# A change to a kernel

A Trainium2 kernel in raw Bass. Each change is traced through the code before it is run; then its result is given, and at the end why.

## The inputs

From the reference program:

~~~python
D_MODEL = 1024
BATCH = 1
SEQ = 2048
DEPTH = 1
ATTN_HEADS = 8
ATTN_KV_HEADS = 2
ATTN_HEAD_DIM = 64
ATTN_GROUP = ATTN_HEADS // ATTN_KV_HEADS
WINDOW = 128
ATTN_BLOCK = 128
ROT_DIM = ATTN_HEAD_DIM // 4
ROPE_THETA = 500000.0
ATTN_Q_WIDTH = ATTN_HEADS * ATTN_HEAD_DIM
ATTN_KV_WIDTH = ATTN_KV_HEADS * ATTN_HEAD_DIM
DN_HEADS = 4
DN_KEY_DIM = 128
DN_VAL_DIM = 128
DN_CONV = 4
DN_CHUNK = 64
DN_K_WIDTH = DN_HEADS * DN_KEY_DIM
DN_V_WIDTH = DN_HEADS * DN_VAL_DIM
DN_CONV_DIM = 2 * DN_K_WIDTH + DN_V_WIDTH
MIX_WIDTH = ATTN_Q_WIDTH + DN_V_WIDTH
FFN_HIDDEN = ((-(-8 * D_MODEL // 3) + 255) // 256) * 256
NORM_EPS = 1e-6
IN_SPLIT_SIZES = (ATTN_Q_WIDTH, ATTN_KV_WIDTH, ATTN_KV_WIDTH, DN_CONV_DIM,
                  DN_HEADS, DN_HEADS, DN_V_WIDTH, D_MODEL, D_MODEL)
IN_WIDTH = sum(IN_SPLIT_SIZES)
kernel_name = "hybrid_swa_sink_gdn_swiglu_adaln"
F32 = jnp.float32
_drawn_inputs = setup_inputs
def setup_inputs(seed: int = 0) -> dict:
    key = jax.random.key(seed)
    ks = jax.random.split(key, 24)
    D = D_MODEL
    def nrm(k, shape, fan_in):
        return jax.random.normal(k, shape, F32) * (fan_in ** -0.5)
    def gain(k, shape):
        return 1.0 + 0.02 * jax.random.normal(k, shape, F32)
    x = jax.random.normal(ks[0], (BATCH, SEQ, D), F32)
    c = jax.random.normal(ks[1], (BATCH, D), F32)
    offset = jax.random.randint(ks[2], (BATCH, 1), 0, 4096, dtype=jnp.int32)
    positions = offset + jnp.arange(SEQ, dtype=jnp.int32)[None, :]
    dt = jnp.exp(jax.random.uniform(ks[13], (DEPTH, DN_HEADS), F32,
                                    jnp.log(0.001), jnp.log(0.1)))
    return {
        "x": x,
        "c": c,
        "positions": positions,
        "ada_w": nrm(ks[3], (DEPTH, D, 6 * D), D),
        "ada_b": 0.01 * jax.random.normal(ks[4], (DEPTH, 6 * D), F32),
        "norm1_g": gain(ks[5], (DEPTH, D)),
        "w_in": nrm(ks[6], (DEPTH, D, IN_WIDTH), D),
        "conv_w": nrm(ks[7], (DEPTH, DN_CONV, 1, DN_CONV_DIM), DN_CONV),
        "q_norm_g": gain(ks[8], (DEPTH, ATTN_HEAD_DIM)),
        "k_norm_g": gain(ks[9], (DEPTH, ATTN_HEAD_DIM)),
        "sinks": 0.5 * jax.random.normal(ks[10], (DEPTH, ATTN_HEADS), F32),
        "a_log": jnp.log(jax.random.uniform(ks[11], (DEPTH, DN_HEADS), F32, 1.0, 16.0)),
        "dt_bias": dt + jnp.log(-jnp.expm1(-dt)),
        "dn_norm_g": gain(ks[12], (DEPTH, DN_VAL_DIM)),
        "w_branch": nrm(ks[14], (DEPTH, MIX_WIDTH, D), ATTN_Q_WIDTH),
        "w_out": nrm(ks[15], (DEPTH, D, D), D),
        "norm2_g": gain(ks[16], (DEPTH, D)),
        "w_gate_up": nrm(ks[17], (DEPTH, D, 2 * FFN_HIDDEN), D),
        "w_down": nrm(ks[18], (DEPTH, FFN_HIDDEN, D), FFN_HIDDEN),
    }
def setup_inputs(seed=0):
    import zlib
    import numpy as np
    out = dict(_drawn_inputs(seed))
    spreads = {}
    factors = {'ada_b': 3.852,
     'norm1_g': 6.297,
     'q_norm_g': 36.043,
     'k_norm_g': 33.046,
     'sinks': 200.0,
     'dn_norm_g': 22.564,
     'norm2_g': 15.323}
    for name, (base, spread) in spreads.items():
        noise = np.random.default_rng([zlib.crc32(name.encode()), seed]).standard_normal(out[name].shape)
        drawn = base * np.exp(spread * noise) if base else spread * noise
        out[name] = __import__('jax').numpy.asarray(drawn.astype(out[name].dtype))
    for name, factor in factors.items():
        out[name] = (out[name] * factor).astype(out[name].dtype)
    return out
~~~

## The kernel

This version passes the check below. Parts that the changes do not touch are left out, as marked.

~~~python
import concourse.bass as bass
from concourse import mybir
import numpy as np
P = 128
D = 1024
SEQ = 2048
HEADS, KV_HEADS, HEAD_DIM = 8, 2, 64
GROUP = HEADS // KV_HEADS
ROT = HEAD_DIM // 4
THETA = 500000.0
DN_HEADS, DN_DIM, TAPS = 4, 128, 4
FFN = 2816
EPS = 1e-6
KD = D // P
BLK = 512
# ... lines 16 to 18 left out
ATW = QKW + KV_HEADS * HEAD_DIM
DNT = 3 * DN_HEADS
NFT = FFN // P
FFN_GROUPS = ((0, 8), (8, 8), (16, 6))
HALO = TAPS - 1
PAIRS = tuple(i + GROUP * a for i in range(GROUP) for a in range(KV_HEADS))
BASE = 32
NBASE = P // BASE
NC = NT * DN_HEADS
GROUPS = P // 32
GCK = 32 + NC
C_DN = ATW
C_BA = C_DN + DNT * P
# ... lines 32 to 39 stand in the diff
U_BRANCH = U_GATE + 2 * KD
U_OUT = U_BRANCH + KD
# ... lines 42 to 48 stand in the diff
J_AT = J_DN + DNT
J_Z = J_AT + 2 * 3
J_GATE = J_Z + 4
J_BRANCH = J_GATE + 2 * KD
J_OUT = J_BRANCH + 2 * KD
J_FFN = J_OUT + 8
J_PER = J_FFN + 2 * NFT + 8 * len(FFN_GROUPS)
# ... lines 56 to 73 stand in the diff
        u, j = u + 2, j + 2
    for first, count in FFN_GROUPS:
        found.append((u, j, first, count))
        u += 2 * count + 8
        j += 2 * count + 8
    return found
def sequence():
# ... lines 81 to 87 stand in the diff
        units += [(U_Z + h, "bank") for h in range(DN_HEADS)]
        units += [(U_GATE + i, "bank") for i in range(2 * KD)] + [(U_BRANCH + i, "two banks") for i in range(KD)]
        units += [(U_OUT + i, "bank") for i in range(8)]
        if b < LAST:
            units += [(U_DN + c, "bank") for c in range(2)]
            banks += ["A"] * 2
        units += [(u, "bank") for u in range(U_FFN, U_PER)]
        for _, count in FFN_GROUPS:
            banks += ["A", "V"] * count + ["V"] * 8
    assert len(units) == NB * U_PER and len(banks) == NB * J_PER
    return units, banks
UNITS, BANKS = sequence()
def emptied(b, j, who):
    return BANKS[:b * J_PER + j].count(who)
def last_uses():
    found, j, halves = [], 0, 0
    for _, kind in UNITS:
        if kind == "half":
# ... lines 106 to 112 stand in the diff
ADA_FIRST, ADA_TURNS = 4, 12
ADA_PIECE = (2, 0, 3, 1) + tuple(range(4, 12))
ADA_ROWS = (0, 1, 2, 3, 8, 9)
ADA_SUMS = (4, 5, 6, 7, 10, 11)
# ... lines 117 to 123 stand in the diff
    def at(self, b, n):
        return b * self.per + (self.before + n)
def layer_program(nc, x, cond, pos, ada_w, ada_bc, g1, g2, qkg, sinks, a_log, dt_bias, conv_w,
                  dn_g, w_ba_cols, wstream, out):
# ... lines 128 to 132 left out
    def at(name, shape, dt, offset):
        t = nc.alloc_sbuf_tensor_at(name, shape, dt, offset=offset)
        return t, offset + -(-int(np.prod(shape[1:])) * size[dt] // 32) * 32
# ... lines 136 to 138 left out
    w_raw = [sb(f"w_raw{s}", [P, UW]) for s in range(RING)]
# ... lines 140 to 142 left out
    h_hi, o = at("h_hi", [P, KD, BLK], fp32r, zone1)
    h_lo, top[0] = at("h_lo", [P, KD, BLK], fp32r, o)
# ... lines 145 to 170 left out
    n_sqb = sb("n_sqb", [P, 2, BLK])
    n_acc = sb("n_acc", [P, BLK])
    gc_full, o = at("gc_full", [GCK, DN_HEADS, P], fp32, top[0] - 6144)
    gc_diag, _ = at("gc_diag", [GCK, DN_HEADS, P], fp32r, o)
# ... lines 175 to 191 left out
    t_sq, _ = at("t_sq", [P, 2 * DN_HEADS, P], fp32, place_s)
# ... lines 193 to 202 left out
    tmp_c, _ = at("tmp_c", [NBASE * NC, BASE * BASE // 4], fp32, o)
    inv_c, _ = at("inv_c", [NBASE * NC, BASE, BASE], fp32, zone5 + 18432)
    acc = [at(f"conv_acc{k}", [P, BLK], fp32, place_t + 2048 * k)[0] for k in range(2)]
    ba_sb, _ = at("ba_sb", [P, BLK], fp32, place_d)
    xs, o = at("xs", [P, KD, BLK], fp32, zone5)
    ada_buf += [at("ada_buf4", [P, KD, 512], fp32, zone5)[0]]
    nf, o = at("nf", [P, 2, BLK], fp32, o)
# ... lines 210 to 224 left out
    ident = sb("ident", [P, P])
    tri = sb("tri", [P, P])
    gtm = sb("gtm", [P, P])
    ones = sb("ones", [P, P])
    ident_r = sb("ident_r", [P, P], fp32r)
    w_ba = sb("w_ba", [P, KD, 32])
# ... lines 231 to 277 left out
    ang_r, o = at("ang_r", [P, NPOS, ROT // 2], fp32, o)
    park_nt, park_at, park_kd, park_vr, image_t, image_u = [
        nc.dram_tensor(f"scratch_{n}", (P, NC, P), fp32, kind="Internal").ap()
# ... lines 281 to 286 stand in the diff
        return gb[:, (j % 4) * 512:(j % 4) * 512 + 1024].rearrange("p (t n) -> p t n", t=NT)
    def m(i, heads=4):
        return mb[:, i * 512:i * 512 + heads * P].rearrange("p (h n) -> p h n", h=heads)
    def ada_bank(turn):
        return mb[:, ADA_BANK[turn] * 512:ADA_BANK[turn] * 512 + 512]
    def ada_total(turn):
        return ada_sum[:, turn % 3, :] if turn < 8 else ada_late[:, turn % 2, :]
    def halves(old):
        return mb[:, 0:1024].rearrange("p (b w n) -> p b w n", b=2, w=4)[:, :, 2 * old:2 * old + 2, :]
    def by_parity(ap):
        return ap.rearrange("p (a b) n -> p b a n", b=2)
    def heads_of(t):
        return slice(t * DN_HEADS, (t + 1) * DN_HEADS)
# ... lines 300 to 305 left out
    def over_heads(ap, n=4):
        return ap.unsqueeze(2).to_broadcast([P, n, P])
    def each_head(ap, n=4):
# ... lines 309 to 315 stand in the diff
    half_done = sig("half_done", HALVES, HALVES)
    a_evac, v_evac = nc.alloc_semaphore("a_evac"), nc.alloc_semaphore("v_evac")
# ... lines 318 to 324 stand in the diff
    x1_out, x1_done = sig("x1_out", KD), sig("x1_done", KD)
    stored = sig("stored", 64, 64)
    ba_evac, ba_turned = sig("ba_evac", 1), sig("ba_turned", 1)
    g_exp, g_add, g_abs, g_y1, g_ln, g_ready, g_sums, g_cp, g_diff, g_all = [
        sig(f"s_g_{s}", 1) for s in ("exp", "add", "abs", "y1", "ln", "ready", "sums", "cp", "diff", "all")]
    gc_rows, gc_spread, gc_high, gc_ready = [sig(s, 1) for s in ("gc_rows", "gc_spread", "gc_high", "gc_ready")]
    at_squared, at_ssq, at_rstd, qk_ready, qk_turned, qT_ready = [
        sig(s, NT) for s in ("at_squared", "at_ssq", "at_rstd", "qk_ready", "qk_turned", "qT_ready")]
    scores, own_copied = [sig(s, 2 * NT) for s in ("scores", "own_copied")]
    maxed, exped, probs_ready = [sig(s, 2 * NT) for s in ("maxed", "exped", "probs_ready")]
    probs_turned, probsT_ready = sig("probs_turned", 2 * NT), sig("probsT_ready", 2 * NT)
    attn_out, attn_saved = sig("attn_out", NT), sig("attn_saved", NT)
    tok_turned, d_sq, d_ssq, d_root, vr_ready, kd_ready, masked, gram, decays, f_ready, q_decayed = [
        sig(s, NT) for s in ("tok_turned", "d_sq", "d_ssq", "d_root", "vr_ready", "kd_ready", "masked", "gram", "decays",
# ... lines 339 to 347 left out
        sig(s, NT) for s in ("x_prod", "x_ready", "y_prod", "t_merged", "ks_prod", "r_ready", "x2_prod", "x2_ready",
                             "up_prod", "u_merged")]
    z_prod, v_ready, kv_prod, s_ready = (sig("z_prod", NT), sig("v_ready", NT), sig("kv_prod", NT), sig("s_ready", NT, 1))
    o_sq, o_ssq, o_rstd, o_ready, o_turned, dn_saved = [
        sig(s, NT) for s in ("o_sq", "o_ssq", "o_rstd", "o_ready", "o_turned", "dn_saved")]
# ... lines 353 to 355 left out
    consts_in, cond_in, pool_set, pos_in, picks_set, picks_summed, w_ba_in = [
        nc.alloc_semaphore(s) for s in ("consts_in", "cond_in", "pool_set", "pos_in", "picks_set", "picks_summed", "w_ba_in")]
    ada_in = [nc.alloc_semaphore(f"ada_in{k}") for k in range(5)]
    c_silu, ada_rows, ada_kept, ada_done, ada_prod, ada_read, ang_done, sin_done, nea_exp = [
        nc.alloc_semaphore(s) for s in ("c_silu", "ada_rows", "ada_kept", "ada_done", "ada_prod", "ada_read", "ang_done",
                                        "sin_done", "nea_exp")]
    zeroed = nc.alloc_semaphore("zeroed")
    ada_half = [nc.alloc_semaphore(f"ada_half{k}") for k in range(4)]
    x_half = nc.alloc_semaphore("x_half")
    alone = nc.alloc_semaphore("alone")
    N_CONSTS, N_COND = 6, 4
    def wait_alone(eng, signal, value):
        eng.wait_ge(signal.sem, value)
        eng.sem_inc(alone, 1)
    x_t = x.rearrange("b k p n -> b p k n")
    out_t = out.rearrange("b k p n -> b p k n")
    with nc.Block() as block:
        @block.sync
        def _(sp):
            for s in (w_ready, full, half_done, silu_done, stored, s_ready):
# ... lines 376 to 380 left out
            first_half, last_half = slice(0, 4), slice(4, 8)
            def load_piece(turn):
                k = ADA_BUFFER[turn]
                sp.dma_start(ada_buf[k][:, first_half, :], ada_w[ADA_PIECE[turn]][:, first_half, :]
# ... lines 385 to 404 stand in the diff
                    sp.wait_ge(ada_rows, ADA_ROWS.index(former[-1]) + 1)
                elif former:
                    sp.wait_ge(ada_done, ADA_SUMS.index(former[-1]) + 1)
# ... lines 408 to 412 left out
            for dst, src in ((gains, qkg), (taps, conv_w), (dng, dn_g)):
                sp.dma_start(dst[:], src).then_inc(consts_in, 16)
            for dst, src in ((snk, sinks), (al, a_log), (dtb, dt_bias)):
                sp.dma_start(dst[:, :], src.to_broadcast([P, src.shape[1]])).then_inc(consts_in, 16)
# ... lines 417 to 461 left out
            for b in range(NB):
                for u in range(U_PER):
# ... lines 464 to 488 left out
                    if u == U_OUT + 5:
                        sp.wait_ge(full.sem, full.at(b, J_OUT))
# ... lines 491 to 506 left out
        def _(pool):
# ... lines 508 to 563 left out
        def _(act):
            act.wait_ge(cond_in, 16 * N_COND)
            act.activation(cs[:, :], cs[:, :], ACT.Silu).then_inc(c_silu, 1)
            def unit_used(b, u):
                g = b * U_PER + u
                if g >= 0:
                    which, n = LAST_USE[g]
# ... lines 571 to 588 stand in the diff
                               ).then_inc(n_high.sem, 1)
            def store_tiles(b, c):
                part = slice(2 * c, 2 * c + 2)
# ... lines 592 to 594 left out
            act.activation(ident_r[:, :], ident[:, :], ACT.Copy)
# ... lines 596 to 608 left out
                    act.wait_ge(x_loaded.sem, 16)
                norm_squares(0, -1, k, xs[:, k, :])
            act.wait_ge(ang_done, 2)
# ... lines 612 to 623 stand in the diff
            for k in range(4, KD):
                norm_high(0, -1, 0, k, h_hi)
            def constants():
                act.wait_ge(consts_in, 16 * N_CONSTS)
                act.activation(nea[:, :], al[:, :], ACT.Exp).then_inc(nea_exp, 1)
            def channel_out(b, c):
# ... lines 630 to 637 stand in the diff
                sums = mb[:, 512:512 + 32].rearrange("p (a t h) -> p a t h", a=2, t=NT)
# ... lines 639 to 645 stand in the diff
                        constants()
                    if c:
                        act.wait_ge(conv_done.sem, conv_done.at(b, c))
# ... lines 649 to 668 left out
                def token_out(c):
                    j = J_AT + 2 * c
                    act.wait_ge(full.sem, full.at(b, j + 2))
                    act.activation(proj[:, :, c * 256:c * 256 + 256], pair(j), ACT.Copy).then_inc(a_evac, 2)
                def z_out(h):
                    act.wait_ge(full.sem, full.at(b, J_Z + h + 1))
                    act.activation(z_act[:, h, :], bank(J_Z + h), ACT.Silu).then_inc(a_evac, 1)
                def squares(t):
                    act.activation(at_sq[:, :], proj[:, t, 0:QKW], ACT.Square).then_inc(at_squared.sem, 1)
                def features(t):
                    act.wait_ge(tok_turned.sem, tok_turned.at(b, t + 1))
                    act.activation(t_sq[:, 0:4, :], m(0), ACT.Square)
                    act.activation(t_sq[:, 4:8, :], m(1), ACT.Square).then_inc(d_sq.sem, 1)
# ... lines 682 to 739 left out
                def begin_inverse():
# ... lines 741 to 745 left out
                    act.activation(flat[:, 0:BASE * BASE:BASE + 1], ones[0:NBASE * NC, 0:BASE], ACT.Copy).then_inc(begun.sem, 1)
# ... lines 747 to 753 left out
                def gate_out(i):
                    act.wait_ge(full.sem, full.at(b, J_GATE + i + 1))
                    act.activation(gates[:, i, :], bank(J_GATE + i), ACT.Copy).then_inc(a_evac, 1)
# ... lines 757 to 769 left out
                def out_squares(t):
                    act.wait_ge(kv_prod.sem, kv_prod.at(b, t + 1))
                    act.activation(lc_v[:, :, :], m(3), ACT.Square).then_inc(o_sq.sem, 1)
# ... lines 773 to 868 left out
                for gi, (u0, j0, f0, count) in enumerate(ffn_places(b)):
                    for f in range(count + 1):
                        if f < count:
                            split(b, u0 + 2 * f + 2)
                            split(b, u0 + 2 * f + 3)
                            act.wait_ge(full.sem, full.at(b, j0 + 2 * f + 1))
                            act.activation(hs[f % 2][:, :], bank(j0 + 2 * f), ACT.Silu).then_inc(a_evac, 1)
                        if f:
                            if f == 1 and gi:
                                act.wait_ge(full.sem, full.at(b, j0))
# ... lines 879 to 887 left out
        def _(dve):
# ... lines 889 to 894 left out
            def modulation(turn):
# ... lines 896 to 898 left out
                dve.tensor_tensor(dst, ada_bank(turn)[:, 0:4], cbias[:, v, half * 4:half * 4 + 4], ALU.add).then_inc(ada_read, 1)
                if v % 3 == 1:
                    dve.drain()
                    dve.tensor_scalar(dst, dst, 1.0, None, ALU.add)
# ... lines 903 to 905 left out
            def ada_sums(turn):
# ... lines 907 to 909 left out
                for k in range(KD):
                    if k == 0:
                        last = dve.tensor_scalar(total, buf[:, k, :], cs[:, 0:1], None, ALU.mult)
                    else:
                        dve.drain()
# ... lines 915 to 921 stand in the diff
                dve.tensor_tensor(w_lo[s][:, :], w_raw[s][:, :], w_hi[s][:, :].bitcast(fp32), ALU.subtract
                                  ).then_inc(w_ready.sem, 1)
# ... lines 924 to 930 stand in the diff
            def norm_scale(b, which, mod, k, x_tile):
                if k == 0:
                    dve.wait_ge(n_spread.sem, n_spread.at(b, which + 1))
                dve.drain()
                root = mb[:, 0:512] if mod else mb[:, 512:1024]
                dve.scalar_tensor_tensor(nf[:, k % 2, :], root, mod_a[:, mod, k:k + 1], x_tile,
                                         ALU.mult, ALU.mult).then_inc(n_scaled.sem, 1)
            def norm_low(b, which, mod, k, hi, lo):
                dve.wait_ge(n_high.sem, n_high.at(b, KD * which + k + 1))
                dve.scalar_tensor_tensor(lo[:, k, :], nf[:, k % 2, :], mod_b[:, mod, k:k + 1],
                                         hi[:, k, :].bitcast(fp32), ALU.add, ALU.subtract).then_inc(n_ready.sem, 1)
            dve.wait_ge(pool_set, 1)
            dve.memset(g_wide[:, :], 0.0)
            dve.tensor_reduce(gather8[:, :], ident[:, :].rearrange("p (q c) -> p c q", c=32)[:, 0:2 * DN_HEADS, :], AX.X, ALU.add)
# ... lines 945 to 948 left out
            dve.tensor_tensor(of_tile[:, 0, :], of_tile[:, 0, :], of_tile[:, 1, :], ALU.add).then_inc(picks_summed, 1)
            dve.wait_ge(cond_in, 16 * N_COND)
            dve.wait_ge(c_silu, 1)
            def angles():
# ... lines 953 to 958 left out
                for quarter, dst in ((0.0, ang_r), (0.25, ang)):
                    dve.tensor_scalar(turn[:, :, :], ang[:, :, :], 1.0 / TWO_PI, quarter, ALU.mult, ALU.add)
                    dve.drain()
                    dve.tensor_scalar(turn[:, :, :], turn[:, :, :], MAGIC, None, ALU.add)
# ... lines 963 to 966 left out
                    for part in (T1, T2, T3):
                        dve.scalar_tensor_tensor(dst[:, :, :], turn[:, :, :], -part, src[:, :, :], ALU.mult, ALU.add)
                        dve.drain()
                        src = dst
                    if quarter:
                        dve.tensor_scalar(dst[:, :, :], dst[:, :, :], float(np.pi / 2), None, ALU.add)
                        dve.drain()
                    dve.tensor_scalar(dst[:, :, :], dst[:, :, :], 3.1415925, -3.1415925, ALU.min, ALU.max
# ... lines 975 to 999 stand in the diff
            first_scale(5)
            modulation(3)
            first_low(4)
            first_scale(6)
            first_low(5)
            first_scale(7)
            first_low(6)
            first_low(7)
            def scales():
                dve.wait_ge(consts_in, 16 * N_CONSTS)
# ... lines 1010 to 1017 left out
            def prepare(b, t, step):
# ... lines 1019 to 1042 left out
                else:
                    dve.drain()
                    dve.tensor_tensor(rot[:, :, 0], rot_c[:, :, 0], rot_s[:, :, 1], ALU.subtract)
                    dve.tensor_tensor(rot[:, :, 1], rot_c[:, :, 1], rot_s[:, :, 0], ALU.add).then_inc(qk_ready.sem, 1)
            for b in range(NB):
# ... lines 1048 to 1051 left out
                def gates_2():
# ... lines 1053 to 1059 left out
                    dve.tensor_scalar(g_y[:, :, :], g_c[:, :, :], 1.0, None, ALU.add).then_inc(g_y1.sem, 1)
# ... lines 1061 to 1068 left out
                def gates_3():
# ... lines 1070 to 1073 left out
                    dve.tensor_tensor(g_c[:, :, :], g_c[:, :, :], g_a[:, :, :], ALU.add)
# ... lines 1075 to 1080 left out
                def gates_4():
                    dve.wait_ge(g_cp.sem, g_cp.at(b, 1))
                    dve.tensor_scalar(g_ngc[:, :, :], gcs[:, 0], -1.0, None, ALU.mult)
                    dve.tensor_tensor(g_r[:, :, :], gcs[:, 1], gcs[:, 0], ALU.subtract).then_inc(g_diff.sem, 1)
                    dve.wait_ge(gc_rows.sem, gc_rows.at(b, 1))
                    dve.tensor_tensor(gc_full[:, :, :], m(2)[0:GCK, 0:1, :].to_broadcast([GCK, DN_HEADS, P]),
# ... lines 1087 to 1099 stand in the diff
                        dve.drain()
                    dve.wait_ge(a_evac, emptied(b, j_dn(b, c) + 1, "A"))
                    dve.wait_ge(silu_done.sem, silu_done.at(b, c - 1))
# ... lines 1103 to 1105 left out
                    for k in range(1, TAPS):
                        dve.drain()
                        last = dve.scalar_tensor_tensor(a, qkv[:, c, k:k + BLK], taps[:, c, k:k + 1], a, ALU.mult, ALU.add)
# ... lines 1109 to 1119 left out
                def key_norms(t):
# ... lines 1121 to 1123 left out
                    dve.tensor_scalar(d_ss[:, :], d_ss[:, :], EPS, None, ALU.add).then_inc(d_ssq.sem, 1)
# ... lines 1125 to 1240 left out
                first = 0
# ... lines 1242 to 1323 left out
                for i in range(KD + 1):
                    if i < KD:
# ... lines 1326 to 1328 left out
                        dve.wait_ge(full.sem, full.at(b, j + 2))
                        dve.wait_ge(gate_open.sem, gate_open.at(b, i + 1))
                        dve.tensor_tensor(br_a[:, :], bank(j), gates[:, 2 * i, :], ALU.mult)
                        dve.tensor_tensor(br_d[:, :], bank(j + 1), gates[:, 2 * i + 1, :], ALU.mult).then_inc(v_evac, 2)
                        dve.drain()
                        dve.tensor_tensor(br_m[i % 2][:, :], br_a[:, :], br_d[:, :], ALU.add).then_inc(mg_full.sem, 1)
# ... lines 1335 to 1342 left out
                def add_tile(j, i, which, done=None):
                    dve.wait_ge(full.sem, full.at(b, j + 1))
# ... lines 1345 to 1350 left out
                split(b, U_OUT + 2)
                dve.wait_ge(x1_loaded.sem, x1_loaded.at(b, 16))
                for i in range(KD):
                    add_tile(J_OUT + i, i, 0, x1_out)
                    if i == 1 and b < LAST:
                        norm_mean(b, NEXT)
                    if b < LAST and i < KD - 1:
                        while waiting:
                            norm_low(b, NEXT, 0, waiting.pop(0), h_hi, h_lo)
                        for k in SCALE_AT.get(i, ()):
                            norm_scale(b, NEXT, 0, k, xs[:, k, :])
                            waiting.append(k)
                    if i > 1:
# ... lines 1364 to 1370 stand in the diff
                    modulation(8)
                    modulation(9)
                norm_mean(b, out_norm(b))
                if b < LAST:
                    split(b, U_FFN + 2)
                    split(b, U_FFN + 3)
                for k in range(KD + 1):
                    if k < KD:
                        norm_scale(b, out_norm(b), 1, k, x1[:, k, :])
                    if k:
                        norm_low(b, out_norm(b), 1, k - 1, h2_hi, h2_lo)
                for gi, (u0, j0, f0, count) in enumerate(ffn_places(b)):
                    for f in range(count + 1):
                        if f < count:
# ... lines 1385 to 1387 left out
                            dve.wait_ge(full.sem, full.at(b, j0 + 2 * f + 2))
# ... lines 1389 to 1401 left out
                    for i in range(KD):
                        split(b, u0 + 2 * count + i + 2)
                        if gi:
                            dve.drain()
                        add_tile(j0 + 2 * count + i, i, 1, x1_done if gi == 2 else None)
# ... lines 1407 to 1413 stand in the diff
                    one = of_32
                else:
                    pe.wait_ge(ada_done, ADA_SUMS.index(turn) + 1)
                    pe.wait_ge(ada_read, turn - 1)
                    one = ones
# ... lines 1419 to 1423 left out
            def ada_row_sums(turn, some=range(KD)):
                if turn >= 2 and 0 in some:
                    pe.wait_ge(ada_read, turn - 1)
                if turn >= ADA_FIRST:
                    pe.wait_ge(ada_in[ADA_BUFFER[turn]], ADA_LANDED[turn])
                for k in some:
                    if turn < ADA_FIRST and k % 4 == 0:
                        pe.wait_ge(ada_in[turn] if k else ada_half[turn], 16)
                    rows = slice(32 * (k % GROUPS), 32 * (k % GROUPS) + 32)
                    last = pe.matmul(ada_bank(turn)[rows, :], cs[:, k:k + 1].to_broadcast([P, 32]),
                                     ada_buf[ADA_BUFFER[turn]][:, k, :], start=(k < GROUPS), stop=(k >= GROUPS))
# ... lines 1435 to 1462 stand in the diff
                    free_bank(b, j)
                for i in range(first, first + count):
                    k, part = kk[i // 3], i % 3
                    w = (w_lo if part == 2 else w_hi)[s][:, k * P:k * P + P]
# ... lines 1467 to 1474 stand in the diff
                    for k in range(KD):
                        rows = slice(32 * (k % GROUPS), 32 * (k % GROUPS) + 32)
                        last = pe.matmul(bank(j)[rows, :], w_ba[:, k, :], part[:, k, :].bitcast(fp32),
# ... lines 1478 to 1484 stand in the diff
                    free_bank(b, j + 1)
                for t in range(NT):
                    for k in range(kn):
                        for part in range(3):
                            l = (lo if part == 1 else hi)[:, half * kn + k, t * P:t * P + P]
                            w = (w_lo if part == 2 else w_hi)[s][:, k * 256:k * 256 + 256]
                            first = half == 0 and k == 0 and part == 0 and t % 2 == 0
                            final = half == 1 and k == kn - 1 and part == 2
                            last = pe.matmul(pair(j)[:, t, :], l, w, start=first, stop=final, skip_group_check=True)
                return last
            def turn_qk(b, t):
                pe.wait_ge(qk_ready.sem, qk_ready.at(b, t + 1))
                for h in range(4):
                    pe.transpose(m(0)[:, h, :], qk[:, h * P:h * P + P], ident[:, :])
                pe.transpose(m(1)[:, 0, :], qk[:, HEADS * HEAD_DIM:QKW], ident[:, :]).then_inc(qk_turned.sem, 1)
            for b in range(NB):
                def feature_pair(u, j, hi, lo, kk, ready, steps=1):
                    for k in kk:
                        ready(k)
                        for s in range(2):
                            last = by_feature(b, u + s, j + s * steps, hi, lo, kk, first=3 * k, count=3)
                            if k == kk[-1]:
                                last.then_inc(full.sem, 1 if s else steps)
                def feature_unit(u, j, hi, lo, steps=1):
# ... lines 1509 to 1528 stand in the diff
                        pe.wait_ge(a_evac, emptied(b, j_ba(b) + 2, "A"))
                        pe.sem_inc(alone, 1)
                        for t in range(NT):
                            last = pe.matmul(mb[:, t * 8:t * 8 + 8], ba_sb[:, t * P:t * P + P], gather8[:, :], start=True, stop=True)
                        last.then_inc(ba_turned.sem, 1)
                    if c == 8:
                        pe.wait_ge(g_ready.sem, g_ready.at(b, 1))
                        g2d = g_g[:, :, :].rearrange("p t h -> p (t h)")
                        pe.matmul(mb[:, 512:528], tri[:, :], g2d, start=True, stop=True)
                        pe.matmul(mb[:, 528:544], ones[:, :], g2d, start=True, stop=True).then_inc(g_sums.sem, 1)
                        pe.matmul(m(2)[0:GCK, 0, :], g_wide[:, :], tri[:, :], start=True, stop=True).then_inc(gc_rows.sem, 1)
                def token_half(u, j, half):
                    last = by_token(b, u + half, j, half, h_hi, h_lo)
                    if half:
                        last.then_inc(full.sem, 2)
# ... lines 1544 to 1547 left out
                def turn_features(t):
# ... lines 1549 to 1558 left out
                    for i in range(3):
                        if t == 0 and i == 2:
                            pe.wait_ge(silu_done.sem, silu_done.at(b, DNT))
# ... lines 1562 to 1593 left out
                def fill(count):
                    count = min(count, 16 * 24 - left[0])
                    while count:
# ... lines 1597 to 1599 left out
                        if at_ + n == 24:
                            last.then_inc(full.sem, 1)
# ... lines 1602 to 1763 left out
                def branch(i, side):
                    u, j = U_BRANCH + i, J_BRANCH + 2 * i + side
                    if side == 0:
                        pe.wait_ge(w_ready.sem, w_ready.at(b, u + 1))
# ... lines 1768 to 1774 stand in the diff
                            w = (w_lo if part == 2 else w_hi)[s][:, kk * P:kk * P + P]
                            side_hi, side_lo = ((oA_hi, oA_lo), (oD_hi, oD_lo))[side]
                            r = (side_lo if part == 1 else side_hi)[:, k, :]
                            last = pe.matmul(bank(j), w, r, start=(k == 0 and part == 0), stop=(k == 3 and part == 2))
                    if side:
                        last.then_inc(full.sem, 2)
# ... lines 1781 to 1792 left out
                for i in range(2, KD):
                    if i == 3 and b < LAST:
                        norm_spread(b, NEXT)
                    feature_unit(U_OUT + i, J_OUT + i, mg_hi, mg_lo)
                    if b == 0 and i in (3, 6):
                        ada_row_sums(8 + i // 6)
                    if b == 0 and i in (5, 7):
                        ada_product(8 + i // 7)
                if b < LAST:
                    u, j = u_dn(b + 1, 0), j_dn(b + 1, 0)
                    pe.wait_ge(n_ready.sem, n_ready.at(b, 4))
                    by_feature(b + 1, u, j, h_hi, h_lo, count=12)
                    norm_stat(b, out_norm(b))
                    pe.wait_ge(n_ready.sem, n_ready.at(b, KD))
                    by_feature(b + 1, u, j, h_hi, h_lo, first=12, count=12).then_inc(full.sem, 1)
# ... lines 1808 to 1815 stand in the diff
                                     lambda k: pe.wait_ge(n_ready.sem, n_ready.at(b, KD * out_norm(b) + k + 1)))
                    for f in range(1 if gi == 0 else 0, count):
# ... lines 1818 to 1823 left out
                    u, j = u0 + 2 * count, j0 + 2 * count
                    feature_pair(u, j, hid_hi, hid_lo, range(count),
                                 lambda k: pe.wait_ge(hid_ready.sem, hid_ready.at(b, f0 + k + 1)))
                    for i in range(2, KD):
                        by_feature(b, u + i, j + i, hid_hi, hid_lo, range(count)).then_inc(full.sem, 1)
def kernel(x, c, positions, ada_w, ada_b, norm1_g, w_in, conv_w, q_norm_g, k_norm_g, sinks, a_log, dt_bias,
# ... lines 1830 to 1834 left out
    w_in_, wb, wo, wgu, wd = f(w_in)[0], f(w_branch)[0], f(w_out)[0], f(w_gate_up)[0], f(w_down)[0]
    columns = np.concatenate([np.arange(h * HEAD_DIM, (h + 1) * HEAD_DIM) for h in PAIRS])
    w_in_ = np.concatenate([w_in_[:, columns], w_in_[:, HEADS * HEAD_DIM:]], axis=1)
    wb = np.concatenate([wb[columns], wb[HEADS * HEAD_DIM:]], axis=0)
    def feature(w, n0):
        return w[:, n0:n0 + P].reshape(KD, P, P).transpose(1, 0, 2).reshape(P, UW)
    def token(w, r0, kn, n0):
        return w[r0:r0 + kn * P, n0:n0 + 256].reshape(kn, P, 256).transpose(1, 0, 2).reshape(P, kn * 256)
# ... lines 1843 to 1850 stand in the diff
        units += [feature(w_in_, C_GA + i * P), feature(w_in_, C_GD + i * P)]
    units += [feature(wb, i * P) for i in range(KD)]
    units += [feature(wo, i * P) for i in range(KD)]
    for first, count in FFN_GROUPS:
        for i in range(first, first + count):
            units += [feature(wgu, i * P), feature(wgu, FFN + i * P)]
        units += [down(first * P, count, i * P) for i in range(KD)]
    assert len(units) == U_PER
    cols = lambda a: f(a).reshape(-1, P).T
# ... lines 1860 to 1888 left out
~~~

## The check

Each version is built for the chip and then run in the instruction-level simulator with its race detector on. The run must end, and the outputs must be finite and agree with the reference within bounds. A version can fail by a data race, a semaphore race, a deadlock, NaN or inf, wrong values, a read of memory that it has not written, or a refusal by the build. The simulator fills memory that was never written with NaN and refuses most reads of bytes that still belong to an earlier tile.

## Change 1, to the kernel above

~~~diff
--- before.py
+++ after.py
@@ -32,8 +32,7 @@
 C_Z = C_BA + 2 * DN_HEADS
 C_GA = C_Z + DN_HEADS * DN_DIM
 C_GD = C_GA + D
-U_BA = 0
-U_DN = U_BA + 1
+U_DN = 0
 U_AT = U_DN + DNT
 U_Z = U_AT + 2 * (ATW // 256)
 U_GATE = U_Z + 4
@@ -42,7 +41,7 @@
 U_FFN = U_OUT + 8
 U_PER = U_FFN + 2 * NFT + 8 * len(FFN_GROUPS)
 RING = 3
-assert U_PER % RING == 0 and U_PER == 123
+assert U_PER == 122
 UW = 1024
 J_BA = 0
 J_DN = J_BA + 2
@@ -56,18 +55,23 @@
 assert J_PER % 4 == 0
 LAST = NB - 1
 NEXT = 0
+OPEN_ADDS = 5
+def adds_of(b, which):
+    if which < 0:
+        return OPEN_ADDS
+    return KD - 2 if b == LAST and which == out_norm(b) else KD - 1
 SQUARE_AT = {2: (0,), 3: (1,), 4: (2,), 5: (3,), 6: (4, 5), 7: (6, 7)}
 SCALE_AT = {2: (0,), 3: (1, 2), 4: (3, 4), 5: (5, 6), 6: (7,)}
 def out_norm(b):
     return 1 if b < LAST else 0
-def u_ba(b):
-    return U_BA + 2 if b else U_BA
 def j_ba(b):
-    return J_BA + 2 if b else J_BA
+    return J_BA + 2
 def u_dn(b, c):
     return U_FFN + c - U_PER if b and c < 2 else U_DN + c
 def j_dn(b, c):
-    return J_FFN + c - J_PER if b and c < 2 else J_DN + c
+    if c >= 2:
+        return J_DN + c
+    return J_FFN + c - J_PER if b else c
 def ffn_places(b):
     u, j, found = U_FFN, J_FFN, []
     if b < LAST:
@@ -81,7 +85,7 @@
     units, banks = [], []
     for b in range(NB):
         dn = range(2 if b else 0, DNT)
-        units += [(U_BA, "two banks")] + [(U_DN + c, "bank") for c in dn]
+        units += [(U_DN + c, "third bank" if c == 2 else "bank") for c in dn]
         banks += ["A"] * (2 + len(dn) + J_BRANCH - J_AT) + ["V"] * (J_FFN - J_BRANCH)
         for i in range(3):
             units += [(U_AT + 2 * i, "half"), (U_AT + 2 * i + 1, "two banks")]
@@ -106,7 +110,7 @@
             halves += 1
             found.append(("half", halves))
         else:
-            j += 1 if kind == "bank" else 2
+            j += {"bank": 1, "two banks": 2, "third bank": 3}[kind]
             found.append(("full", j))
     return found, halves // NB
 LAST_USE, HALVES = last_uses()
@@ -117,7 +121,7 @@
 ADA_BUFFER = (0, 1, 2, 3, 0, 1, 0, 1, 0, 1, 4, 4)
 ADA_LANDED = (16, 16, 16, 16, 48, 48, 80, 80, 112, 112, 32, 64)
 ADA_BANK = (2, 3, 2, 3, 2, 2, 2, 2, 2, 3, 2, 3)
-ADA_ISSUE = {4: (4,), 7: (5,), 19: (6,), 21: (7,), U_OUT + 6: (8,), U_OUT + 8: (9,), U_FFN + 8: (10,), U_FFN + 16: (11,)}
+ADA_ISSUE = {4: (4,), 6: (5,), 18: (6,), 20: (7,), U_OUT + 6: (8,), U_OUT + 8: (9,), U_FFN + 8: (10,), U_FFN + 16: (11,)}
 class Signal:
     def __init__(self, sem, per, before=0):
         self.sem, self.per, self.before = sem, per, before
@@ -281,6 +285,8 @@
         for n in ("nt", "at", "kd", "vr", "t", "u")]
     gb = nc.alloc_psum_tensor("gb", [P, 4 * 512], fp32)
     mb = nc.alloc_psum_tensor("mb", [P, 4 * 512], fp32)
+    def slot(b, u):
+        return (b * U_PER + u) % RING
     def bank(j):
         return gb[:, (j % 4) * 512:(j % 4) * 512 + 512]
     def pair(j):
@@ -309,7 +315,13 @@
         return ap.unsqueeze(1).to_broadcast([P, n, P])
     def sig(name, per, before=0):
         return Signal(nc.alloc_semaphore(name), per, before)
-    w_loaded = [sig(f"w_loaded{s}", 16 * U_PER // RING) for s in range(RING)]
+    w_loaded = [nc.alloc_semaphore(f"w_loaded{s}") for s in range(RING)]
+    def square_of(which, k):
+        if k == 0:
+            return n_acc[:, :]
+        if which < 0 and k % 4 >= 2:
+            return nf[:, k % 2, :]
+        return n_sqb[:, k % 2, :]
     w_high = sig("w_high", U_PER)
     w_ready = sig("w_ready", U_PER, RING)
     full = sig("full", J_PER, J_PER)
@@ -318,7 +330,7 @@
     conv_done = sig("conv_done", DNT)
     silu_done = sig("silu_done", DNT, 2)
     n_sq, n_scaled, n_high, n_ready = [sig(f"n_{s}", 2 * KD, KD) for s in ("sq", "scaled", "high", "ready")]
-    n_added = sig("n_added", 2 * (KD - 1), KD - 1)
+    n_added = sig("n_added", 2 * (KD - 1), OPEN_ADDS)
     n_stat, n_ms, n_pow, n_spread = [sig(f"n_{s}", 2, 1) for s in ("stat", "ms", "pow", "spread")]
     x_loaded = sig("x_loaded", 64, 16)
     x1_loaded = sig("x1_loaded", 16)
@@ -385,20 +397,22 @@
                              ).then_inc(ada_half[turn] if turn < ADA_FIRST else ada_in[k], 16)
                 sp.dma_start(ada_buf[k][:, last_half, :], ada_w[ADA_PIECE[turn]][:, last_half, :]).then_inc(ada_in[k], 16)
             def load_unit_at_once(u):
-                sp.dma_start(w_raw[u][:, :], wstream[u]).then_inc(w_loaded[u].sem, 16)
+                sp.dma_start(w_raw[u][:, :], wstream[u]).then_inc(w_loaded[u], 16)
             sp.dma_start(pos_i[:, :], pos).then_inc(pos_in, 16)
             load_piece(0)
             sp.dma_start(xs[:, first_half, :], x_t[0, :, first_half, :]).then_inc(x_half, 16)
             sp.dma_start(xs[:, last_half, :], x_t[0, :, last_half, :]).then_inc(x_loaded.sem, 16)
             load_piece(1)
-            for u in range(RING):
-                load_unit_at_once(u)
-            sp.dma_start(w_ba[:, :, :], w_ba_cols).then_inc(w_ba_in, 16)
+            load_unit_at_once(0)
+            load_unit_at_once(1)
             load_piece(2)
             load_piece(3)
+            load_unit_at_once(2)
+            sp.dma_start(w_ba[:, :, :], w_ba_cols).then_inc(w_ba_in, 16)
             def load_unit(b, u):
                 sp.wait_ge(w_ready.sem, b * U_PER + (u + 1))
-                sp.dma_start(w_raw[u % RING][:, :], wstream[UNITS[b * U_PER + u][0]]).then_inc(w_loaded[u % RING].sem, 16)
+                s = slot(b, u)
+                sp.dma_start(w_raw[s][:, :], wstream[UNITS[b * U_PER + u][0]]).then_inc(w_loaded[s], 16)
             def load_later(turn):
                 former = [t for t in range(turn) if ADA_BUFFER[t] == ADA_BUFFER[turn]]
                 if former and former[-1] in ADA_ROWS:
@@ -571,18 +585,20 @@
                     signal = full if which == "full" else half_done
                     act.wait_ge(signal.sem, signal.at(0, n))
             def split(b, u):
-                s = u % RING
+                s = slot(b, u)
                 if b * U_PER + u >= NB * U_PER:
                     return
-                act.wait_ge(w_loaded[s].sem, b * w_loaded[s].per + 16 * (u // RING + 1))
+                act.wait_ge(w_loaded[s], 16 * ((b * U_PER + u) // RING + 1))
                 unit_used(b, u - RING)
                 act.activation(w_hi[s][:, :], w_raw[s][:, :], ACT.Copy).then_inc(w_high.sem, 1)
             def norm_squares(b, which, k, x_tile):
                 if k == 0 and which >= 0:
                     act.wait_ge(n_stat.sem, n_stat.at(b, which))
-                if k > 2:
+                if which < 0 and k > 4:
+                    act.wait_ge(n_added.sem, k - 4)
+                if which >= 0 and k > 2:
                     act.wait_ge(n_added.sem, n_added.at(b, (KD - 1) * which + k - 2))
-                act.activation(n_sqb[:, k % 2, :] if k else n_acc[:, :], x_tile, ACT.Square).then_inc(n_sq.sem, 1)
+                act.activation(square_of(which, k), x_tile, ACT.Square).then_inc(n_sq.sem, 1)
             def norm_high(b, which, mod, k, hi):
                 act.wait_ge(n_scaled.sem, n_scaled.at(b, KD * which + k + 1))
                 act.activation(hi[:, k, :], nf[:, k % 2, :], ACT.Identity, bias=mod_b[:, mod, k:k + 1]
@@ -612,12 +628,13 @@
             act.activation(sinb[:, :, :], ang_r[:, :, :], ACT.Sin).then_inc(sin_done, 1)
             act.activation(cosb[:, :, :], ang[:, :, :], ACT.Sin).then_inc(sin_done, 1)
             keep_rows(1)
-            for u in range(RING):
-                split(0, u)
+            split(0, 0)
             act.wait_ge(ada_read, 2)
-            for k in range(3):
-                norm_high(0, -1, 0, k, h_hi)
+            norm_high(0, -1, 0, 0, h_hi)
+            split(0, 1)
+            norm_high(0, -1, 0, 1, h_hi)
             keep_rows(2)
+            norm_high(0, -1, 0, 2, h_hi)
             norm_high(0, -1, 0, 3, h_hi)
             keep_rows(3)
             act.wait_ge(ada_read, 4)
@@ -630,8 +647,11 @@
                 act.wait_ge(full.sem, full.at(b, j_dn(b, c) + 1))
                 act.activation(qkv[:, c, HALO:], bank(j_dn(b, c)), ACT.Copy).then_inc(a_evac, 1)
             for b in range(NB):
-                if b:
-                    split(b, u_ba(b) + 2)
+                if b == 0:
+                    split(0, 2)
+                    channel_out(0, 0)
+                    split(0, 3)
+                    channel_out(0, 1)
                 act.wait_ge(full.sem, full.at(b, j_ba(b) + 2))
                 act.activation(ba_sb[:, :], bank(j_ba(b)), ACT.Copy).then_inc(a_evac, 2)
                 ba = mb[:, 0:NT * 8].rearrange("p (t n) -> p t n", t=NT)
@@ -639,7 +659,7 @@
                 for c in range(DNT + 1):
                     if c == 8:
                         act.wait_ge(stored.sem, stored.at(b, 0))
-                    if c < DNT and (b == 0 or c >= 2):
+                    if 2 <= c < DNT:
                         split(b, u_dn(b, c) + 2)
                         channel_out(b, c)
                     if b == 0 and c == 3:
@@ -915,7 +935,7 @@
                         last = dve.scalar_tensor_tensor(total, buf[:, k, :], cs[:, k:k + 1], total, ALU.mult, ALU.add)
                 last.then_inc(ada_done, 1)
             def split(b, u):
-                s = u % RING
+                s = slot(b, u)
                 if b * U_PER + u >= NB * U_PER:
                     return
                 dve.wait_ge(w_high.sem, b * U_PER + (u + 1))
@@ -924,7 +944,7 @@
             def norm_add(b, which, k):
                 dve.wait_ge(n_sq.sem, n_sq.at(b, KD * which + k + 1))
                 dve.drain()
-                dve.tensor_tensor(n_acc[:, :], n_acc[:, :], n_sqb[:, k % 2, :], ALU.add).then_inc(n_added.sem, 1)
+                dve.tensor_tensor(n_acc[:, :], n_acc[:, :], square_of(which, k), ALU.add).then_inc(n_added.sem, 1)
             def norm_mean(b, which):
                 dve.wait_ge(n_stat.sem, n_stat.at(b, which + 1))
                 dve.tensor_scalar(n_ss[:, :], mb[:, 0:NT], 1.0 / D, EPS, ALU.mult, ALU.add).then_inc(n_ms.sem, 1)
@@ -975,25 +995,24 @@
                                       ).then_inc(ang_done, 1)
                     dve.drain()
             angles()
-            for k in range(1, KD):
+            for k in range(1, OPEN_ADDS + 1):
                 norm_add(0, -1, k)
             modulation(0)
             norm_mean(0, -1)
-            split(0, 0)
             def first_scale(k):
                 norm_scale(0, -1, 0, k, xs[:, k, :])
             def first_low(k):
                 norm_low(0, -1, 0, k, h_hi, h_lo)
             first_scale(0)
+            first_scale(1)
             modulation(1)
-            first_scale(1)
+            split(0, 0)
+            first_low(0)
             split(0, 1)
-            first_low(0)
+            first_low(1)
             first_scale(2)
-            first_low(1)
-            split(0, 2)
+            first_low(2)
             first_scale(3)
-            first_low(2)
             first_low(3)
             modulation(2)
             first_scale(4)
@@ -1087,13 +1106,15 @@
                                       of_head[0:GCK, :].unsqueeze(2).to_broadcast([GCK, DN_HEADS, P]), ALU.mult
                                       ).then_inc(gc_spread.sem, 1)
                 ba = mb[:, 0:NT * 8].rearrange("p (t n) -> p t n", t=NT)
-                if b:
-                    split(b, u_ba(b) + 2)
+                if b == 0:
+                    split(0, 2)
                 dve.tensor_copy(qkv[:, 0:8, 0:HALO], halo[:, 0:8, :])
                 dve.drain()
                 for c in range(DNT):
-                    if b == 0 or c >= 2:
+                    if c >= 2:
                         split(b, u_dn(b, c) + 2)
+                    elif b == 0 and c == 1:
+                        split(0, 3)
                     if c == 8:
                         dve.wait_ge(stored.sem, stored.at(b, 0))
                         dve.tensor_copy(qkv[:, 8:DNT, 0:HALO], halo[:, 8:DNT, :])
@@ -1364,7 +1385,8 @@
                         norm_add(b, out_norm(b), i - 1)
                     if i < KD - 1:
                         split(b, U_OUT + i + 3)
-                norm_add(b, out_norm(b), KD - 1)
+                if adds_of(b, out_norm(b)) == KD - 1:
+                    norm_add(b, out_norm(b), KD - 1)
                 while waiting:
                     norm_low(b, NEXT, 0, waiting.pop(0), h_hi, h_lo)
                 if b == 0:
@@ -1407,7 +1429,6 @@
         @block.tensor
         def _(pe):
             pe.wait_ge(pool_set, 1)
-            pe.wait_ge(c_silu, 1)
             def ada_product(turn):
                 if turn in ADA_ROWS:
                     pe.wait_ge(ada_kept, ADA_ROWS.index(turn) + 1)
@@ -1435,28 +1456,44 @@
                 if KD - 1 in some:
                     last.then_inc(ada_rows, 1)
             def norm_stat(b, which):
-                pe.wait_ge(n_added.sem, n_added.at(b, (KD - 1) * (which + 1)))
+                adds = adds_of(b, which)
+                alone = range(adds + 1, KD)
+                pe.wait_ge(n_added.sem, adds if which < 0 else n_added.at(b, (KD - 1) * which + adds))
+                if alone:
+                    pe.wait_ge(n_sq.sem, n_sq.at(b, KD * (which + 1)))
                 for t in range(NT):
-                    last = pe.matmul(mb[:, t:t + 1], n_acc[:, t * P:t * P + P], ones[:, 0:1], start=True, stop=True)
+                    cols = slice(t * P, t * P + P)
+                    last = pe.matmul(mb[:, t:t + 1], n_acc[:, cols], ones[:, 0:1], start=True, stop=not alone)
+                    for k in alone:
+                        last = pe.matmul(mb[:, t:t + 1], square_of(which, k)[:, cols], ones[:, 0:1], start=False,
+                                         stop=(k == KD - 1))
                 last.then_inc(n_stat.sem, 1)
+            def keep_warm(j, count):
+                for _ in range(count):
+                    pe.matmul(bank(j)[:, 0:P], ident[:, :], ident[:, :], start=True, stop=True)
             def norm_spread(b, which, k=1):
                 pe.wait_ge(n_pow.sem, n_pow.at(b, which + 1))
                 for t in range(NT):
                     last = pe.matmul(m(k)[:, t, :], n_rs[:, t:t + 1].to_broadcast([P, P]), ident[:, :], start=True, stop=True)
                 last.then_inc(n_spread.sem, 1)
+            keep_warm(3, 14)
+            pe.wait_ge(c_silu, 1)
             ada_row_sums(0)
+            keep_warm(3, 4)
             ada_product(0)
+            keep_warm(3, 17)
             ada_row_sums(1, range(4))
             norm_stat(0, -1)
             ada_row_sums(1, range(4, KD))
             norm_spread(0, -1)
             ada_product(1)
+            keep_warm(3, 5)
             def free_bank(b, j):
                 g = b * J_PER + j - 4
                 if g >= 0:
                     pe.wait_ge(a_evac if BANKS[g] == "A" else v_evac, emptied(0, g + 1, BANKS[g]))
             def by_feature(b, u, j, hi, lo, kk=range(KD), first=0, count=None):
-                s, n = u % RING, 3 * len(kk)
+                s, n = slot(b, u), 3 * len(kk)
                 count = n if count is None else count
                 if first == 0:
                     pe.wait_ge(w_ready.sem, w_ready.at(b, u + 1))
@@ -1467,8 +1504,7 @@
                     r = (lo if part == 1 else hi)[:, k, :]
                     last = pe.matmul(bank(j), w, r, start=(i == 0), stop=(i == n - 1))
                 return last
-            def by_group(b, u, j, hi, lo):
-                pe.wait_ge(w_ready.sem, w_ready.at(b, u + 1))
+            def by_group(b, j, hi, lo):
                 pe.wait_ge(w_ba_in, 16)
                 free_bank(b, j)
                 for part in (hi, lo):
@@ -1478,7 +1514,7 @@
                                          start=(part is hi and k < GROUPS), stop=(part is lo and k >= GROUPS))
                 return last
             def by_token(b, u, j, half, hi, lo, kn=4):
-                s = u % RING
+                s = slot(b, u)
                 pe.wait_ge(w_ready.sem, w_ready.at(b, u + 1))
                 if half == 0:
                     free_bank(b, j)
@@ -1509,20 +1545,20 @@
                     by_feature(b, u, j, hi, lo).then_inc(full.sem, steps)
                 if b == 0:
                     for k in range(KD):
-                        if k in (1, 2):
-                            ada_row_sums(k + 1)
+                        if k < 2:
+                            ada_row_sums(2, range(4 * k, 4 * k + 4))
                         if k == 3:
                             ada_product(2)
+                            ada_row_sums(3)
+                        if k == 4:
                             ada_product(3)
+                            keep_warm(3, 6)
                         pe.wait_ge(n_ready.sem, k + 1)
                         for c in range(2):
-                            last = by_feature(b, U_DN + c, J_DN + c, h_hi, h_lo, first=3 * k, count=3)
-                            if k == KD - 1 and c == 0:
-                                by_group(b, U_BA, J_BA, h_hi, h_lo).then_inc(full.sem, 2)
+                            last = by_feature(b, U_DN + c, j_dn(0, c), h_hi, h_lo, first=3 * k, count=3)
                             if k == KD - 1:
                                 last.then_inc(full.sem, 1)
-                else:
-                    by_group(b, u_ba(b), j_ba(b), h_hi, h_lo).then_inc(full.sem, 2)
+                by_group(b, j_ba(b), h_hi, h_lo).then_inc(full.sem, 2)
                 for c in range(2, DNT):
                     feature_unit(u_dn(b, c), j_dn(b, c), h_hi, h_lo)
                     if c == 2:
@@ -1768,7 +1804,7 @@
                     if i == 0:
                         pe.wait_ge(oT_ready.sem, oT_ready.at(b, side + 1))
                     free_bank(b, j)
-                    s = u % RING
+                    s = slot(b, u)
                     for k in range(4):
                         for part in range(3):
                             kk = 4 * side + k
@@ -1808,8 +1844,12 @@
                     norm_spread(b, out_norm(b), 0)
                     by_feature(b + 1, u + 1, j + 1, h_hi, h_lo).then_inc(full.sem, 1)
                 else:
+                    free_bank(b, J_FFN + 2)
+                    keep_warm(J_FFN + 2, 6)
                     norm_stat(b, out_norm(b))
+                    keep_warm(J_FFN + 2, 5)
                     norm_spread(b, out_norm(b), 0)
+                    keep_warm(J_FFN + 2, 9)
                 for gi, (u0, j0, f0, count) in enumerate(ffn_places(b)):
                     if gi == 0:
                         feature_pair(u0, j0, h2_hi, h2_lo, range(KD),
@@ -1843,8 +1883,7 @@
     def down(r0, kn, n0):
         part = wd[r0:r0 + kn * P, n0:n0 + P].reshape(kn, P, P).transpose(1, 0, 2).reshape(P, kn * P)
         return np.pad(part, ((0, 0), (0, UW - kn * P)))
-    units = [feature(w_in_, C_BA)]
-    units += [feature(w_in_, C_DN + i * P) for i in range(DNT)]
+    units = [feature(w_in_, C_DN + i * P) for i in range(DNT)]
     units += [token(w_in_, h * 512, 4, n * 256) for n in range(3) for h in range(2)]
     units += [feature(w_in_, C_Z + h * P) for h in range(DN_HEADS)]
     for i in range(KD):
~~~

### Trace

1. The hunks, in order:
- U_BA goes, U_DN = 0, U_PER = 122, `adds_of` is new. `j_ba` is 2 always; `j_dn` is c for c < 2 in block 0.
- `sequence`/`last_uses`: kind "third bank". ADA_ISSUE keys move.
- `slot(b,u)`, plain semaphores `w_loaded`, `square_of` (n_acc, n_sqb, nf); n_added starts at 5.
- SP: initial load order, slot in `load_unit`.
- ACT: slot and count in `split`, square waits, opening order, splits 2 and 3, channel_out 0 and 1 before ba.
- DVE: slot, square source, five opening adds, opening order, splits, last add skipped in LAST.
- PE: c_silu wait moved, `norm_stat` with lone squares, `keep_warm` (gb banks 3 and 2), `by_group` without a unit, ada order.
- Host: the first unit is dropped.

2. Unit numbering. U_AT = 12, U_Z = 18, U_GATE = 22, U_BRANCH = 38, U_OUT = 46, U_FFN = 54, and 54+44+24 = 122. The host list starts with the 12 DN units, so wstream agrees. Block 0 lists 122+2 units, middle blocks 122, LAST 120; the sum is 488 = 4*122. Block 1 begins at offset 2 with c=2, and `u_dn(1,2)` = 2. Agrees.

3. Since 122 % 3 = 2, are slots continuous across blocks? `slot` uses `(b * U_PER + u) % RING`. For DN 0 of block 1, used early, u = 54-122 = -68 with b=1 gives global 54, the same unit and slot 0. `by_feature`, `by_token`, `branch`, both splits and the load use it. The load count `16 * ((b * U_PER + u) // RING + 1)` gives 16 for unit 2, 32 for unit 3, and 656 for unit 122 (slot 2), its 41st load. A reload waits for w_ready of the unit three before, which follows the ACT wait on its DMA, so one DMA per semaphore is in flight. That matters because the Trainium skill's DMA page warns about two DMAs sharing a semaphore. Closed.

4. Banks. J_AT = 14, J_OUT = 56, J_FFN = 64, J_PER = 132. Block 0: DN 0 and 1 take j 0 and 1, ba takes 2 and 3, c=2 takes 4. Block 1 starts at global 134: ba at 2, c=2 at 4. LAST_USE: unit 0 gets full 1, unit 1 gets 2, unit 2 gets 2+3 = 5. PE increments full by 1, 1, 2 (`by_group(...).then_inc(full.sem, 2)`), then 1 for c=2: 5. In block 1, c=2 gets 132+5, also right.

5. Does a_evac follow? ACT evacuates ch0 (1), ch1 (2), ba (+2 = 4), ch2 (5). PE at c=2: `free_bank` j=4 waits 1; ba turning waits `emptied(b, j_ba(b) + 2, "A")` = 4. DVE c=2 waits emptied(0,5) = 5. j=6 waits 3, met at 4. All satisfied in issue order.

6. Split order. ACT in block 0: 0, 1, 2, 3, then c=2 gives 4. DVE: 0, 1, `split(0, 2)`, `split(0, 3)` at c=1, then 4. For block 1 the last FFN tile of block 0 is unit 123, and its split looks ahead to 125, which is (1,3); c=2 then splits (1,4). No gap and no double. ACT `split(0, 3)` needs full 1 (PE finishes unit 0) and load 3, which needs w_ready 4, given by DVE `split(0, 0)`. DVE `split(0, 3)` needs only those. No cycle.

7. Opening squares. Targets for k=0..7: n_acc, n_sqb1, nf0, nf1, n_sqb0, n_sqb1, nf0, nf1. ACT waits `n_added` >= k-4: k=5 waits for add 1, k=6 for add 2, k=7 for add 3, each the reader of the reused buffer. DVE adds 1..5. PE waits n_added 5 and `n_sq.at(0, 0)` = 8, then accumulates squares 6 and 7 from nf0 and nf1. All eight are counted.

8. Is nf overwritten by `first_scale(0)` while PE reads it? `norm_scale` at k=0 waits n_spread, incremented by a matmul after `norm_stat` on PE, and the TensorE page of the Trainium skill says MATMULs complete in program order. first_scale(1) follows on DVE. Closed. Whether the angle temporaries share nf's bytes (squares 2 and 3 now come before ang_done) stands in omitted placement lines; nothing printed shows an overlap.

9. PSUM groups in `norm_stat`: each column t starts with start=True, adds two lone terms, and stops before t+1 starts. Clearing the bank's bits harms only an open group; the open one, ada turn 1, is in mb bank 3, while the sums are in bank 0. Turn 2's row sums, split over k=0 and k=1, sit in mb bank 2 with only gb matmuls between. Safe under the PSUM page's zero-region rule.

10. Opening deadlock test. PE: rows 0, product 0, half of rows 1, stat, rest, spread, product 1. DVE: scale 0, scale 1, modulation(1), split 0, low 0, split 1, low 1, scale 2, low 2. ACT: keep_rows(1), split 0, ada_read 2, high 0, split 1, high 1, keep_rows(2), high 2. keep_rows(2) needs rows 2, which PE ends at k=1 after k=0 took n_ready 1 and w_ready of units 0 and 1; those need only low 0 and split 1. PE k=2 wants n_ready 3, from high 2 and low 2, now free. At k=3: product 2, rows 3 (ada_read 2), n_ready 4 from low 3. keep_rows(3) follows; product 3 comes at k=4 before the n_ready 5 wait. DVE modulation(3) then gives ada_read 4 and high 4 proceeds. No cycle.

11. nf reuse in that order: scale 2 writes nf0 after low 0, which waited n_high 1; scale 3 writes nf1 after low 1, which waited n_high 2; scale 4 follows low 2. Scale 4 reads mod_a from modulation(2) behind a drain. Piece order (2, 0, 3, 1) makes turns 0 and 1 serve k < 4, turns 2 and 3 the rest. Ordered.

12. LAST: adds 1..6 come from i=2..7, add 7 is skipped. PE waits `n_added.at(3, 6)` and `n_sq.at(3, 8)`, then reads n_sqb1, holding square 7, written after add 5. For earlier norms seven adds each give 14 per block plus the opening 5, matching `sig("n_added", 2 * (KD - 1), OPEN_ADDS)`.

13. `keep_warm`: ident is ready after pool_set, which PE still awaits. gb bank 3 is untouched until j=7 and has no reader before. In LAST, J_FFN+2 is bank 2; `free_bank` waits for the V evacuation of j=62, whose tile PE has already produced. The real j=66 follows on PE with a fresh start. No reader or collision.

14. `by_group` lost w_ready but its weights are w_ba, guarded by `w_ba_in`; h_hi and h_lo are covered by n_ready 8 in block 0, and in later blocks by the `n_ready.at(b, KD)` wait between the two halves of DN 0. The moved c_silu wait still precedes the first cs read. The local name `alone` in `norm_stat` shadows the semaphore only inside it. ADA_ISSUE keys drop by one where units shifted; key 4 needs only rows 0.

15. Weighing: every printed count and order closes. The riskiest access is the square in nf read by PE, closed by the n_spread wait in `norm_scale`; the placement of nf against early temporaries is the residual doubt. The forecast is that the version passes.

Verdict before the run: it passes the check (chance of passing: 84 in 100).

### Result

The version failed with a data race.

~~~text
RaceCondition: Single-core race (core 0)
READ(taps_153) without proper synchronization with prior op WRITE(taps_153) that updates consts_in to 32, but this READ only waited on consts_in >= 0. The prior op is SDMA packets on HWDGE queue of SP (qSPDynamicHW) engines 0,1,2,3,4,5,6,7,8,9,10,11,12,13,14,15 (#20 on engine 0).
Prior Instruction I-238 :  SP DMACopy out=[dt.float32@taps_153_set:[[48, 128], [1, 48]]] in=[dt.float32@in_conv_w_set:[[48, 128], [1, 48]]] queue=qSPDynamicHW mode=Copy oob_is_err=True cce_op=AluOpType.bypass single_packet=False ant_dge_precooked=True  update:S[consts_in]+=16
Current Instruction I-5566 : DVE TensorScalarPtr out=[dt.float32@conv_acc0_123_set:[[512, 128], [1, 512]]] in=[dt.float32@qkv_73_set:[[6180, 128], [1, 512]], dt.float32@taps_153_set:[[48, 128], [1, 1]]] op0=AluOpType.mult reverse0=False op1=AluOpType.bypass reverse1=False apply_transpose=False is_tensor_scalar_addr=False is_scalar_tensor_tensor=False is_tensor_tensor_scan=False negate_second_output=False 
~~~

## Trying a fix

The message pairs the SP DMA that fills `taps` (`consts_in` to 32) with a DVE multiply reading `taps` into `conv_acc0`, with no wait on `consts_in`. For c=0 DVE waits `emptied(0, 1, "A")`. Formerly ACT ran `split(0, 3)` before `channel_out(0, 0)`; unit 3's load is likely issued after the constants, so its landing covered `taps` indirectly. The change moved `channel_out(0, 0)` ahead of `split(0, 3)`, and DVE's `split(0, 3)` to c=1, leaving only `split(0, 2)`, whose load precedes the constants. DVE needs its own wait before its first convolution. All six DMAs share the semaphore, so only 96 proves that `taps` landed. A wait before the c loop also covers later DVE constant reads and keeps the new split order; ACT's `constants()` already waits.

~~~diff
--- before.py
+++ after.py
@@ -1109,4 +1109,5 @@
                 if b == 0:
                     split(0, 2)
+                    dve.wait_ge(consts_in, 16 * N_CONSTS)
                 dve.tensor_copy(qkv[:, 0:8, 0:HALO], halo[:, 0:8, :])
                 dve.drain()
~~~

The wait for `16 * N_CONSTS` is the full count of the six constant DMAs, so every `taps` read in program order after it is closed. SP issues those DMAs before its block loop, and nothing printed makes them depend on a DVE convolution, so a deadlock is unlikely. The wait adds no increment and no memory. The remaining risk is a later fault hidden by this one, mainly in the last block's shortened sum or in left-out aliases. Chance of passing: 85 in 100.

The patched version passed the check.

The run confirms that the added wait ends the report and uncovers no later fault; the patched version was not run on a chip. It cures the fault: DVE waits for all six constant DMAs before reading `taps`. The halo copy ahead of the loop, which reads no constant, now waits too. That unit 3's load follows the constants was guessed from left-out lines, and the try marked it likely.

## Why change 1 failed

The deciding rule is that a read of what an SP DMA wrote needs a wait that covers the write. The DMA page of the Trainium skill says that only a full completion count shows that the data has landed. It also says that a semaphore increment lands after all earlier writes of its SDMA engine, which is how a wait on a later load could cover `taps` before the change. A chip lacks the order too and could read stale taps; whether timing hides that was not run.

The trace in hindsight. Step 6 missed the fault. It wrote "DVE: 0, 1, `split(0, 2)`, `split(0, 3)` at c=1, then 4" and "No gap and no double", which is true of the weight units. But it treated each split only as producer of a weight unit and assumed that moving it past the first convolution cost nothing else. Step 5 likewise checked only the a_evac counts.

The printed code offered the check. The convolution reads `taps[:, c, k:k + 1]`, and the printed waits on `consts_in` are in `constants()`, which ACT reaches at c == 3, and in DVE's `scales()`, whose call is not printed. Asking what makes `taps` ready at c = 0 raises the question. Step 15's "every printed count and order closes" therefore claimed more than had been checked, and its riskiest access, nf, was not the one that failed.

To carry over. When a renumbering or reorder moves a wait on a later DMA of a queue past a reader, list every tensor loaded earlier on that queue, such as the convolution taps, and find the wait that still covers its first read.
